# PEER expert sum shared between TensorE and VectorE through an SBUF side accumulator, with the sub-key table moved into the arena and reloaded for every block

A Trainium2 kernel in raw Bass, reviewed for correctness before it was run.

## The reference

~~~python
import jax, jax.numpy as jnp
from jax import lax
import numpy as np
D_MODEL = 1024
BATCH = 1
SEQ = 512
DEPTH = 2
N_MIXERS = 2
N_A_LAYERS = (DEPTH + 1) // 2
N_B_LAYERS = DEPTH // 2
RMS_EPS = 1e-6
GLA_HEADS = 4
GLA_DK = D_MODEL // 2 // GLA_HEADS
GLA_DV = D_MODEL // GLA_HEADS
GLA_GATE_RANK = 16
GLA_TAU = 16.0
GLA_CHUNK = 64
GLA_IN = 2 * GLA_HEADS * GLA_DK + 2 * GLA_HEADS * GLA_DV + GLA_GATE_RANK
SWA_HEAD_DIM = 64
SWA_Q_HEADS = D_MODEL // SWA_HEAD_DIM
SWA_KV_HEADS = 2
SWA_GROUP = SWA_Q_HEADS // SWA_KV_HEADS
SWA_WINDOW = 128
SWA_BLOCK = 128
ROPE_THETA = 500000.0
ROPE_DIM = SWA_HEAD_DIM // 4
SWA_IN = (SWA_Q_HEADS + 2 * SWA_KV_HEADS) * SWA_HEAD_DIM
PEER_HEADS = 8
PEER_N_KEYS = 128
PEER_N_EXPERTS = PEER_N_KEYS * PEER_N_KEYS
PEER_QDIM = 128
PEER_HALF = PEER_QDIM // 2
PEER_TOPK = 16
PEER_TOKEN_BLOCK = 128
kernel_name = "hybrid_gla_swa_peer_trunk"
def rms_norm(t, gain):
    t32 = t.astype(jnp.float32)
    y = t32 * lax.rsqrt(jnp.mean(t32 * t32, axis=-1, keepdims=True) + RMS_EPS)
    return (y * gain.astype(jnp.float32)).astype(t.dtype)
def gla_mixer(h, w_in, w_alpha, b_alpha, norm_gain, w_out):
    B, S, _ = h.shape
    H, dk, dv, C = GLA_HEADS, GLA_DK, GLA_DV, GLA_CHUNK
    proj = h @ w_in
    q, k, v, r, lr = jnp.split(proj, [H * dk, 2 * H * dk, 2 * H * dk + H * dv, 2 * H * dk + 2 * H * dv], axis=-1)
    log_a = jax.nn.log_sigmoid((lr @ w_alpha + b_alpha).astype(jnp.float32)) / GLA_TAU
    nc = S // C
    def to_chunks(t, d):
        return t.astype(jnp.float32).reshape(B, nc, C, H, d).transpose(1, 0, 3, 2, 4)
    qc = to_chunks(q, dk) * (dk ** -0.5)
    kc = to_chunks(k, dk)
    vc = to_chunks(v, dv)
    gc = to_chunks(log_a, dk)
    causal = jnp.tril(jnp.ones((C, C), dtype=bool))
    def step(state, xs):
        qb, kb, vb, gb = xs
        b = jnp.cumsum(gb, axis=-2)
        b_last = b[..., -1:, :]
        q_dec = qb * jnp.exp(b)
        k_inv = kb * jnp.exp(-b)
        attn = jnp.where(causal, jnp.einsum('bhid,bhjd->bhij', q_dec, k_inv), 0.0)
        o = jnp.einsum('bhij,bhjv->bhiv', attn, vb) + jnp.einsum('bhid,bhdv->bhiv', q_dec, state)
        k_fwd = kb * jnp.exp(b_last - b)
        state = jnp.exp(b_last[..., 0, :])[..., None] * state + jnp.einsum('bhjd,bhjv->bhdv', k_fwd, vb)
        return state, o
    s0 = jnp.zeros((B, H, dk, dv), jnp.float32)
    _, o = lax.scan(step, s0, (qc, kc, vc, gc))
    o = o.transpose(1, 0, 3, 2, 4).reshape(B, S, H, dv)
    o = rms_norm(o, norm_gain).reshape(B, S, H * dv)
    o = o * jax.nn.silu(r.astype(jnp.float32))
    return o.astype(h.dtype) @ w_out
def apply_partial_rotary(t, cos, sin):
    half = ROPE_DIM // 2
    t32 = t.astype(jnp.float32)
    x1, x2, rest = t32[..., :half], t32[..., half:ROPE_DIM], t32[..., ROPE_DIM:]
    rot = jnp.concatenate([x1 * cos - x2 * sin, x2 * cos + x1 * sin, rest], axis=-1)
    return rot.astype(t.dtype)
def swa_mixer(h, positions, w_in, b_in, q_gain, k_gain, sinks, w_out, b_out):
    B, S, _ = h.shape
    Hq, Hkv, G, hd, BLK = SWA_Q_HEADS, SWA_KV_HEADS, SWA_GROUP, SWA_HEAD_DIM, SWA_BLOCK
    proj = h @ w_in + b_in
    q, k, v = jnp.split(proj, [Hq * hd, (Hq + Hkv) * hd], axis=-1)
    q = rms_norm(q.reshape(B, S, Hq, hd), q_gain)
    k = rms_norm(k.reshape(B, S, Hkv, hd), k_gain)
    v = v.reshape(B, S, Hkv, hd)
    inv_freq = ROPE_THETA ** (-jnp.arange(0, ROPE_DIM, 2, dtype=jnp.float32) / ROPE_DIM)
    ang = positions.astype(jnp.float32)[..., None] * inv_freq
    cos, sin = jnp.cos(ang)[:, :, None, :], jnp.sin(ang)[:, :, None, :]
    q = apply_partial_rotary(q, cos, sin)
    k = apply_partial_rotary(k, cos, sin)
    nb = S // BLK
    qb = q.reshape(B, nb, BLK, Hkv, G, hd)
    def with_prev(t):
        t = t.reshape(B, nb, BLK, Hkv, hd)
        prev = jnp.pad(t[:, :-1], ((0, 0), (1, 0), (0, 0), (0, 0), (0, 0)))
        return jnp.concatenate([prev, t], axis=2)
    kk, vv = with_prev(k), with_prev(v)
    scores = jnp.einsum('bnqhgd,bnkhd->bhgnqk', qb, kk).astype(jnp.float32) * (hd ** -0.5)
    rel = jnp.arange(BLK)[:, None] + BLK - jnp.arange(2 * BLK)[None, :]
    band = (rel >= 0) & (rel < SWA_WINDOW)
    key_pos = jnp.arange(nb)[:, None] * BLK + jnp.arange(2 * BLK)[None, :] - BLK
    mask = band[None] & (key_pos >= 0)[:, None, :]
    scores = jnp.where(mask, scores, -jnp.inf)
    sink = sinks.astype(jnp.float32).reshape(Hkv, G)[None, :, :, None, None]
    m = jnp.maximum(scores.max(axis=-1), sink)
    p = jnp.exp(scores - m[..., None])
    denom = p.sum(axis=-1) + jnp.exp(sink - m)
    p = p / denom[..., None]
    o = jnp.einsum('bhgnqk,bnkhd->bnqhgd', p.astype(vv.dtype), vv).reshape(B, S, Hq * hd)
    return o @ w_out + b_out
def peer_ffn(h, w_q, sub_keys, u, v):
    B, S, D = h.shape
    T = B * S
    K, BLK = PEER_TOPK, PEER_TOKEN_BLOCK
    xt = h.reshape(T // BLK, BLK, D)
    def block(xb):
        q = (xb @ w_q).reshape(BLK, PEER_HEADS, PEER_QDIM)
        s1 = jnp.einsum('thd,hkd->thk', q[..., :PEER_HALF], sub_keys[:, 0]).astype(jnp.float32)
        s2 = jnp.einsum('thd,hkd->thk', q[..., PEER_HALF:], sub_keys[:, 1]).astype(jnp.float32)
        v1, i1 = lax.top_k(s1, K)
        v2, i2 = lax.top_k(s2, K)
        cand = (v1[..., :, None] + v2[..., None, :]).reshape(BLK, PEER_HEADS, K * K)
        sc, ci = lax.top_k(cand, K)
        e = jnp.take_along_axis(i1, ci // K, axis=-1) * PEER_N_KEYS + jnp.take_along_axis(i2, ci % K, axis=-1)
        g = jax.nn.softmax(sc, axis=-1)
        ue = u[e]
        ve = v[e]
        a = jax.nn.gelu(jnp.einsum('thkd,td->thk', ue, xb).astype(jnp.float32), approximate=False) * g
        return jnp.einsum('thk,thkd->td', a.astype(xb.dtype), ve)
    return lax.map(block, xt).reshape(B, S, D)
def setup_inputs(seed: int = 0) -> dict:
    key = jax.random.key(seed)
    ks = jax.random.split(key, 20)
    f32 = jnp.float32
    D = D_MODEL
    def w(k, shape, fan_in):
        return jax.random.normal(k, shape, f32) * (fan_in ** -0.5)
    def gain(k, shape):
        return 1.0 + 0.02 * jax.random.normal(k, shape, f32)
    return {
        "x": jax.random.normal(ks[0], (BATCH, SEQ, D), f32),
        "positions": jnp.broadcast_to(jnp.arange(SEQ, dtype=jnp.int32), (BATCH, SEQ)),
        "ln_mix": gain(ks[1], (DEPTH, D)),
        "ln_ffn": gain(ks[2], (DEPTH, D)),
        "gla_w_in": w(ks[3], (N_A_LAYERS, D, GLA_IN), D),
        "gla_w_alpha": w(ks[4], (N_A_LAYERS, GLA_GATE_RANK, GLA_HEADS * GLA_DK), GLA_GATE_RANK),
        "gla_b_alpha": 0.1 * jax.random.normal(ks[5], (N_A_LAYERS, GLA_HEADS * GLA_DK), f32),
        "gla_norm": gain(ks[6], (N_A_LAYERS, GLA_HEADS, GLA_DV)),
        "gla_w_out": w(ks[7], (N_A_LAYERS, GLA_HEADS * GLA_DV, D), GLA_HEADS * GLA_DV),
        "swa_w_in": w(ks[8], (N_B_LAYERS, D, SWA_IN), D),
        "swa_b_in": 0.02 * jax.random.normal(ks[9], (N_B_LAYERS, SWA_IN), f32),
        "swa_q_norm": gain(ks[10], (N_B_LAYERS, SWA_HEAD_DIM)),
        "swa_k_norm": gain(ks[11], (N_B_LAYERS, SWA_HEAD_DIM)),
        "swa_sinks": 0.5 * jax.random.normal(ks[12], (N_B_LAYERS, SWA_Q_HEADS), f32),
        "swa_w_out": w(ks[13], (N_B_LAYERS, SWA_Q_HEADS * SWA_HEAD_DIM, D), SWA_Q_HEADS * SWA_HEAD_DIM),
        "swa_b_out": 0.02 * jax.random.normal(ks[14], (N_B_LAYERS, D), f32),
        "peer_w_q": w(ks[15], (DEPTH, D, PEER_HEADS * PEER_QDIM), D),
        "peer_keys": w(ks[16], (DEPTH, PEER_HEADS, 2, PEER_N_KEYS, PEER_HALF), PEER_HALF),
        "peer_u": w(ks[17], (DEPTH, PEER_N_EXPERTS, D), D),
        "peer_v": w(ks[18], (DEPTH, PEER_N_EXPERTS, D), D),
    }
def reference(x, positions, ln_mix, ln_ffn, gla_w_in, gla_w_alpha, gla_b_alpha, gla_norm, gla_w_out,
              swa_w_in, swa_b_in, swa_q_norm, swa_k_norm, swa_sinks, swa_w_out, swa_b_out,
              peer_w_q, peer_keys, peer_u, peer_v):
    h = x
    for layer in range(DEPTH):
        j = layer // N_MIXERS
        hn = rms_norm(h, ln_mix[layer])
        if layer % N_MIXERS == 0:
            mix = gla_mixer(hn, gla_w_in[j], gla_w_alpha[j], gla_b_alpha[j], gla_norm[j], gla_w_out[j])
        else:
            mix = swa_mixer(hn, positions, swa_w_in[j], swa_b_in[j], swa_q_norm[j], swa_k_norm[j],
                            swa_sinks[j], swa_w_out[j], swa_b_out[j])
        h = h + mix
        h = h + peer_ffn(rms_norm(h, ln_ffn[layer]), peer_w_q[layer], peer_keys[layer], peer_u[layer], peer_v[layer])
    return h
_drawn_inputs = setup_inputs
def setup_inputs(seed=0):
    import zlib
    import numpy as np
    out = dict(_drawn_inputs(seed))
    spreads = {}
    factors = {'ln_ffn': 8.0,
     'gla_norm': 5.104,
     'swa_b_in': 3.134,
     'swa_q_norm': 8.0,
     'swa_k_norm': 8.0,
     'swa_sinks': 148.375,
     'swa_b_out': 3.37,
     'peer_w_q': 3.1,
     'peer_keys': 3.089,
     'peer_u': 3.403,
     'peer_v': 3.084}
    for name, (base, spread) in spreads.items():
        noise = np.random.default_rng([zlib.crc32(name.encode()), seed]).standard_normal(out[name].shape)
        drawn = base * np.exp(spread * noise) if base else spread * noise
        out[name] = __import__('jax').numpy.asarray(drawn.astype(out[name].dtype))
    for name, factor in factors.items():
        out[name] = (out[name] * factor).astype(out[name].dtype)
    return out
~~~

## The kernel before

This version passed the check below.

Parts that the change does not touch are left out, as marked.

~~~python
from contextlib import ExitStack
import numpy as np
import concourse.bass as bass
from concourse import mybir
F32 = mybir.dt.float32
U32 = mybir.dt.uint32
I32 = mybir.dt.int32
ALU = mybir.AluOpType
ACT = mybir.ActivationFunctionType
AX = mybir.AxisListType.X
P = 128
D = 1024
SEQ = 512
BLOCKS = SEQ // P
KT = D // P
EPS = 1e-6
HEADS_A, DK, DV, CHUNK, RANK, TAU = 4, 128, 256, 64, 16, 16.0
HEADS_Q, HEADS_KV, HD, WINDOW = 16, 2, 64, 128
GROUP = HEADS_Q // HEADS_KV
ROPE_HALF = HD // 4 // 2
THETA = 500000.0
HEADS_P, KEYS, HALF, TOPK = 8, 128, 64, 16
EXPERTS = KEYS * KEYS
PICKS = HEADS_P * TOPK
SLOTS = 8
ROUNDS = PICKS // SLOTS
STAGES = 2 * BLOCKS
STRIP = 256
STRIPS = (20, 13)
RESIDENT = 8
STREAMED = tuple(s - RESIDENT for s in STRIPS)
FREED = ([None, None, None, "r", None, None, None, "y", None, "pq0", None, "pq1"],
         ["y", None, "pq0", None, "pq1"])
GAIN_AT = (6, 2)
BEAT = 2
BEATS = PICKS // BEAT
AT = {
    "gla": {"sq": 4, "var": 4, "h": 5, "hT": 6, "q0": 8, "lr": 9, "q1": 9, "k0": 10, "k1": 12, "alpha": 10,
            "absx": 13, "ln": 14, "b": 14, "decay": 14, "qd": 16, "v0": 15, "v1": 16, "v2": 18, "v3": 19, "v": 21,
            "attn": 21, "mask": 22, "r0": 22, "r1": 23, "r2": 24, "upd": 25, "r3": 26, "silu": 27, "state0": 29,
            "o0": 30, "o1": 34, "state1": 36, "osqrt": 36, "o": 36, "oT": 36, "out0": 39, "out1": 40, "out2": 42,
            "out3": 43, "x2": 46, "var2": 47, "h2": 47, "h2T": 47, "pq0": 47, "pq1": 47, "pqa": 47, "sca": 48,
            "pq2": 49, "pq3": 52, "pqb": 54, "scb": 55, "topa0": 48, "topa1": 49, "topa2": 52, "cana0": 53,
            "cana1": 54, "cana2": 55, "expa": 55, "keya0": 56, "keya1": 57, "topb0": 57, "topb1": 57, "topb2": 57,
            "canb0": 60, "canb1": 61, "canb2": 62, "expb": 62, "keyb0": 63, "keyb1": 63},
    "swa": {"sq": 3, "var": 3, "h": 4, "hT": 4, "q0": 5, "q1": 6, "q2": 7, "q3": 8, "kv": 9, "qsq": 11, "qvar": 11,
# ... lines 47 to 52 left out
LOWEST = -3.0e38
HIDDEN = -1e30
SELECT = {
    "pe": ["h2T", "pq0", "scores0", "pq1", "scores1"],
    "act": ["sq2", "sqrt2", "h2T", "pq0", "pq1", "gexp0", "gexp1"],
    "dve": ["x2", "var2", "h2", "gshift0", "experts0", "gshift1", "experts1"],
}
EVENTS = {
    "gla": {
        "pe": ["hT", "q", "lr", "k", "alpha", "v", "attn", "kfT", "upd", "r", "o", "oT", "y"] + SELECT["pe"],
        "act": ["sq", "sqrt", "hT", "lr", "exp", "ln", "decay", "v", "kf", "silu", "osq", "osqrt", "oT"]
# ... lines 64 to 73 left out
}
class Prep:
    def __init__(self, kind, p):
        self.kind, self.p = kind, p
        self.layer = 0 if kind == "gla" else 1
    def value(self, engine, event):
        names = EVENTS[self.kind][engine]
# ... lines 81 to 86 left out
    def slot_uses(self, n):
        slot = n % 2
        per = [(STREAMED[l] + 1 - slot) // 2 for l in (0, 1)]
        return self.p * per[self.layer] + (n // 2 + 1 + (0 if self.layer == 0 else BLOCKS * per[0]))
def alone(eng, passed):
    eng.sem_inc(passed, 1)
class Steps:
    def __init__(self, eng, sem, passed):
# ... lines 95 to 107 left out
def build(nc, x, positions, gain_mix, gain_ffn, strips0, strips1, w_lr, w_alpha, b_alpha, gla_gain,
          b_in, b_out, qk_gain, sinks, keys0, keys1, uv0, uv1, out):
    strips = (strips0, strips1)
    tables = (uv0, uv1)
    h1 = nc.dram_tensor("h1", [SEQ, D], F32, kind="Internal").ap()
    with ExitStack() as ctx:
        def sb(name, shape, dt=F32):
            return ctx.enter_context(nc.sbuf_tensor(name, shape, dt))
        def sem(name):
            return ctx.enter_context(nc.semaphore(name))
        ring = sb("ring", [P, SLOTS, 2 * D])
        pick_now = sb("pick_now", [P, 2, SLOTS], U32)
        pick = sb("pick", [P, BLOCKS * PICKS], U32)
        gate = sb("gate", [P, BLOCKS * PICKS])
        h_now = sb("h_now", [P, D])
        dots = sb("dots", [P, SLOTS])
        gelu = sb("gelu", [P, SLOTS])
        coef = sb("coef", [P, SLOTS])
        diag = sb("diag", [P, 4, P])
        resident = sb("resident", [P, RESIDENT, KT, STRIP])
        stream = sb("stream", [P, 2, KT, STRIP])
        arena = sb("arena", [P, 8192])
        xc = sb("xc", [P, D])
        actT = sb("actT", [P, KT, P])
        past = sb("past", [P, D])
        keysT = sb("keysT", [P, HEADS_P, KEYS])
        ident = sb("ident", [P, P])
        causal = sb("causal", [P, P])
        band = sb("band", [P, 2 * P])
        ones = sb("ones", [1, P])
        scan_keep = sb("scan_keep", [P, P])
        iota16 = sb("iota16", [P, TOPK])
        gmix = sb("gmix", [P, 2, KT])
        wlr = sb("wlr", [P, KT, RANK])
        balpha = sb("balpha", [P, HEADS_A])
# ... lines 143 to 151 left out
        acc = ctx.enter_context(nc.psum_tensor("acc", [P, D], F32))
        ps = ctx.enter_context(nc.psum_tensor("ps", [P, 6, 512], F32))
        got = [sem(f"got{s}") for s in range(SLOTS)]
        used = [sem(f"used{s}") for s in range(SLOTS)]
        picks_copied = sem("picks_copied")
        started = sem("started")
        dotted = sem("dotted")
        gelued = sem("gelued")
        weighed = sem("weighed")
        diag_ready = sem("diag_ready")
        seeded = sem("seeded")
        acc_taken = sem("acc_taken")
        stored = sem("stored")
        h_taken = sem("h_taken")
        said = {"pe": sem("pe_said"), "act": sem("act_said"), "dve": sem("dve_said")}
        own = {"pe": sem("pe_step"), "act": sem("act_step"), "dve": sem("dve_step"), "pool": sem("pool_step")}
        passed = {e: sem(e + "_passed") for e in own}
        x_loaded = sem("x_loaded")
        gain_loaded = sem("gain_loaded")
        small_loaded = sem("small_loaded")
        bias_loaded = sem("bias_loaded")
# ... lines 173 to 176 left out
        consts_late = sem("consts_late")
        keys_loaded = sem("keys_loaded")
        consts_made = sem("consts_made")
        consts_act = sem("consts_act")
        consts_dve = sem("consts_dve")
        N_CONST_LOADS, N_CONST_LATE = 3, 4
        N_CONST_MADE = 14
        def area(lo, *dims):
            n = int(np.prod(dims))
            v = arena[:, lo:lo + n]
            if len(dims) == 2:
                return v.rearrange("p (a b) -> p a b", a=dims[0])
            if len(dims) == 3:
                return v.rearrange("p (a b c) -> p a b c", a=dims[0], b=dims[1])
            return v
        y_sb = area(0, D)
        h_next = area(5 * D, D)
# ... lines 194 to 221 left out
        s_o = area(6400, HEADS_Q, HD)
        bias_in = arena[0:1, 6400:7680]
        bias_out = arena[0:1, 4096:5120]
        s_rope = area(7424, 4, HEADS_Q + HEADS_KV, ROPE_HALF)
        pqT = area(0, HEADS_P, P)
        c_rest = area(1024, HEADS_P, KEYS)
        cand = area(2048, HEADS_P // 2, TOPK, TOPK)
        cand_rest = area(3072, HEADS_P // 2, TOPK * TOPK)
        onehot = area(4096, HEADS_P // 2 * TOPK, TOPK)
        top = area(6144, 2 * HEADS_P, TOPK)
        topi = area(6400, 2 * HEADS_P, TOPK).bitcast(U32)
        topf = area(6656, 2 * HEADS_P, TOPK)
        best = area(6912, HEADS_P, TOPK)
        besti = area(7040, HEADS_P, TOPK).bitcast(U32)
        ab = area(7168, 2, HEADS_P, TOPK).bitcast(U32)
        abf = area(7424, 2, HEADS_P, TOPK)
        ef = area(7680, 2, HEADS_P, TOPK)
        gsm = area(7936, 2, HEADS_P)
        state0 = past[:, 0:D].rearrange("p (h v) -> p h v", h=HEADS_A)
        kT = past[:, 0:2 * 2 * P].rearrange("p (h t) -> p h t", h=HEADS_KV)
        vv = past[:, 4 * P:6 * P].rearrange("p (b n) -> p b n", b=2)
        def two_banks(a, b):
            return ps[:, a:b + 1, :].rearrange("p a n -> p (a n)")
        def said_by(eng, who, prep, event):
            eng.wait_ge(said[who], prep.value(who, event))
        def before(prep):
            if isinstance(prep.p, int) and prep.layer == 1:
                return Prep("gla", BLOCKS - 1)
            return Prep(prep.kind, prep.p - 1)
        def weight(prep, n):
            if n < RESIDENT:
                return resident[:, n]
            return stream[:, (n - RESIDENT) % 2]
        def out0(prep):
            return 12 if prep.layer == 0 else 5
        def pq0(prep):
            return 16 if prep.layer == 0 else 9
        def beside(eng, anchor, half, prep_parts):
            per = SLOTS // BEAT
            done = 0
            def serve(until):
                nonlocal done
                while done < until:
                    r, beat = divmod(done, per)
                    if beat == 0 and until - done >= 2 * per:
                        n = (until - done) // per
                        alone(eng, anchor)
                        with eng.Fori(r, r + n) as rr:
                            half(rr, 0, per)
                        done += n * per
                    else:
                        n = min(per - beat, until - done)
                        half(r, beat, n)
                        done += n
            for beat in prep_parts:
                serve(beat)
            serve(BEATS)
        block = ctx.enter_context(nc.Block())
        @block.sync
        def _(sp):
            def freed(prep, n):
                event = FREED[prep.layer][n]
                if event is None:
                    sp.wait_ge(strip_used, prep.strips_used(n))
                else:
                    said_by(sp, "pe", prep, event)
            def load_block(prep):
                first = isinstance(prep.p, int)
                src = x if prep.layer == 0 else h1
                stage = prep.p + BLOCKS * prep.layer
                if not (first and prep.layer == 0):
                    sp.wait_ge(seeded, stage)
                if prep.layer == 1:
                    sp.wait_ge(stored, prep.p * 16 + 17)
                sp.dma_start(xc[:], src[bass.ds(prep.p * P, P), :]).then_inc(x_loaded, 16)
                if not (first and prep.layer == 0):
                    said_by(sp, "dve", before(prep), "experts1")
                if prep.layer == 0:
                    sp.dma_start(walpha, w_alpha).then_inc(small_loaded, 16)
                else:
                    sp.dma_start(bias_in, b_in).then_inc(small_loaded, 16)
                if first and prep.layer == 1:
                    said_by(sp, "pe", Prep("gla", BLOCKS - 1), "scores1")
                    sp.dma_start(keysT[:], keys1).then_inc(keys_loaded, 16)
            def load_kept(prep):
                if isinstance(prep.p, int):
                    for n in range(RESIDENT):
                        sp.dma_start(resident[:, n].rearrange("p k c -> p (k c)"), strips[prep.layer][n])\
                          .then_inc(res_loaded[n], 16)
            def load_streamed(prep):
                first = isinstance(prep.p, int)
                for n in range(STREAMED[prep.layer]):
                    if n == 2 and first and prep.layer == 0:
                        sp.dma_start(keysT[:], keys0).then_inc(keys_loaded, 16)
                    if n == GAIN_AT[prep.layer]:
                        said_by(sp, "pe", prep, "oT")
                        sp.dma_start(ffn_gain, gain_ffn[prep.layer:prep.layer + 1, :]).then_inc(gain_loaded, 16)
                        if prep.layer == 1:
                            sp.dma_start(bias_out, b_out).then_inc(bias_loaded, 16)
                    if n >= 2:
                        freed(prep, n - 2)
                    elif not (first and prep.layer == 0):
                        last = STREAMED[before(prep).layer] - 1
                        freed(before(prep), last if last % 2 == n else last - 1)
                    sp.dma_start(stream[:, n % 2].rearrange("p k c -> p (k c)"),
                                 strips[prep.layer][RESIDENT + n]).then_inc(slot_loaded[n % 2], 16)
            def preps(prep):
                load_block(prep)
                load_kept(prep)
                load_streamed(prep)
            def close(s, layer):
                sp.wait_ge(acc_taken, s * 2 + 3)
                dst = h1 if layer == 0 else out
                sp.dma_start(dst[bass.ds((s - layer * BLOCKS) * P, P), :], y_sb).then_inc(stored, 16)
            load_block(Prep("gla", 0))
            for dst, src in ((gmix[:], gain_mix), (wlr[:], w_lr), (balpha[:], b_alpha)):
                sp.dma_start(dst, src).then_inc(consts_loaded, 16)
            load_kept(Prep("gla", 0))
            for dst, src in ((ggla[:], gla_gain),
                             (gqk[:].rearrange("p a d -> p (a d)"), qk_gain.to_broadcast([P, 2 * HD])),
                             (sink[:], sinks.to_broadcast([P, HEADS_Q])), (posi, positions)):
                sp.dma_start(dst, src).then_inc(consts_late, 16)
            load_streamed(Prep("gla", 0))
            with sp.Fori(0, BLOCKS - 1) as s:
                preps(Prep("gla", s + 1))
                close(s, 0)
            preps(Prep("swa", 0))
            close(BLOCKS - 1, 0)
            with sp.Fori(BLOCKS, STAGES - 1) as s:
                preps(Prep("swa", s - (BLOCKS - 1)))
                close(s, 1)
            close(STAGES - 1, 1)
            sp.wait_ge(stored, 16 * STAGES + 1)
        @block.gpsimd
        def _(pool):
            step = Steps(pool, own["pool"], passed["pool"])
            made = [0]
            def const(ins):
                made[0] += 1
                ins.then_inc(consts_made, 1)
                pool.wait_ge(consts_made, made[0])
            const(pool.memset(ident[:], 0.0))
            const(pool.affine_select(out=ident[:], in_=ident[:], compare_op=ALU.not_equal, fill=1.0, base=0,
                                     pattern=[[-1, P]], channel_multiplier=1))
            const(pool.memset(causal[:], 1.0))
# ... lines 367 to 386 left out
            for i in range(SLOTS):
                pool.memset(pick_now[:, 0, i:i + 1], 0).then_inc(used[i], 1)
            pool.memset(pick_now[:, 1, :], 0).then_inc(started, 1)
            def stage(s, prep, layer):
                for part in range(2):
# ... lines 392 to 394 left out
                    with pool.Fori(part * ROUNDS // 4, (part + 1) * ROUNDS // 4) as pair:
                        for half in range(2):
# ... lines 397 to 402 left out
                            for i in range(SLOTS):
                                pool.wait_ge(used[i], n + 1)
                                alone(pool, passed["pool"])
                                pool.indirect_dma_start(
# ... lines 407 to 415 left out
        def _(dve):
# ... lines 417 to 433 left out
            def normed(prep, at):
# ... lines 435 to 439 left out
                say(prep, "h", dve.tensor_scalar(hn.rearrange("p k t -> p (k t)"), xc[:], r, None, ALU.mult))
            def gla(prep, at):
                step.restart()
                yield from normed(prep, at)
# ... lines 444 to 511 left out
            def swa(prep, at):
# ... lines 513 to 516 left out
                NH = HEADS_Q + HEADS_KV
# ... lines 518 to 612 left out
            def choose(prep, at, part, heads):
# ... lines 614 to 638 left out
                step.settle()
                for half in range(2):
                    rows = slice(half * HEADS_P + heads[0], half * HEADS_P + heads[-1] + 1)
                    step.mark(dve.tensor_copy(topf[:, rows], topi[:, rows]))
                flat = cand.rearrange("p h a b -> p h (a b)")
                for i, h in enumerate(heads):
                    step.mark(dve.tensor_tensor(
                        cand[:, i],
                        top[:, h, :].rearrange("p (a o) -> p a o", o=1).to_broadcast([P, TOPK, TOPK]),
                        top[:, HEADS_P + h, :].rearrange("p (o b) -> p o b", o=1).to_broadcast([P, TOPK, TOPK]),
                        ALU.add))
                step.settle()
                for i, h in enumerate(heads):
                    step.mark(dve.max(best[:, h, 0:8], flat[:, i]))
                yield at["can" + letter + "1"]
                step.settle()
# ... lines 655 to 659 left out
                for i, h in enumerate(heads):
                    step.mark(dve.max(best[:, h, 8:16], cand_rest[:, i]))
                step.settle()
                for i, h in enumerate(heads):
                    step.mark(dve.max_index(besti[:, h, 8:16], best[:, h, 8:16], cand_rest[:, i]))
                say(prep, f"gshift{part}", dve.tensor_tensor(
                    ef[:, 0, hs], best[:, hs], best[:, hs, 0:1].to_broadcast([P, n_h, TOPK]), ALU.subtract))
                yield at["key" + letter + "0"]
# ... lines 668 to 670 left out
                step.settle()
                step(dve.tensor_copy(abf[:, :, hs], ab[:, :, hs]))
                said_by(dve, "act", prep, f"gexp{part}")
                step(dve.tensor_reduce(gsm[:, 0, hs], ef[:, 1, hs], AX, ALU.add))
                step(dve.reciprocal(gsm[:, 1, hs], gsm[:, 0, hs]))
                cols = bass.ds(prep.p * PICKS + part * (PICKS // 2), PICKS // 2)
                step(dve.tensor_tensor(
                    gate[:, cols].rearrange("p (h k) -> p h k", h=n_h), ef[:, 1, hs],
                    gsm[:, 1, hs].rearrange("p (h o) -> p h o", o=1).to_broadcast([P, n_h, TOPK]), ALU.mult))
                for half in range(2):
                    for h in heads:
                        step.mark(dve.tensor_tensor(
                            onehot[:, h % 4 * TOPK:(h % 4 + 1) * TOPK, :],
                            abf[:, half, h, :].rearrange("p (k o) -> p k o", o=1).to_broadcast([P, TOPK, TOPK]),
                            iota16[:].rearrange("p (o j) -> p o j", o=1).to_broadcast([P, TOPK, TOPK]),
                            ALU.is_equal))
                    step.settle()
                    for h in heads:
                        o = onehot[:, h % 4 * TOPK:(h % 4 + 1) * TOPK, :]
                        step.mark(dve.tensor_tensor(
                            o, o, topf[:, half * HEADS_P + h, :].rearrange("p (o j) -> p o j", o=1).to_broadcast(
                                [P, TOPK, TOPK]), ALU.mult))
                    step.settle()
                    step(dve.tensor_reduce(ef[:, half, hs].rearrange("p h k -> p (h k)"), onehot, AX,
                                           ALU.add))
                    if half == 0:
                        yield at["key" + letter + "1"]
                step(dve.scalar_tensor_tensor(ef[:, 0, hs], ef[:, 0, hs], float(KEYS), ef[:, 1, hs], ALU.mult,
                                              ALU.add))
                say(prep, f"experts{part}", dve.tensor_copy(pick[:, cols],
                                                           ef[:, 0, hs].rearrange("p h k -> p (h k)")))
            def preps(prep):
                return (gla if prep.kind == "gla" else swa)(prep, AT[prep.kind])
            def take_h(s):
                dve.wait_ge(dotted, s * PICKS + 1)
                dve.tensor_copy(h_now[:], h_next).then_inc(h_taken, 1)
                dve.wait_ge(h_taken, s + 1)
            def serve(s):
                def part(r, beat, n):
                    for i in range(beat * BEAT, (beat + n) * BEAT):
                        dve.wait_ge(got[i], (s * ROUNDS + r) * 16 + 16)
                        dve.tensor_tensor_reduce(ring[:, i, 0:D], ring[:, i, 0:D], h_now[:], 1.0, 0.0, ALU.mult,
                                                 ALU.add, dots[:, i:i + 1]).then_inc(dotted, 1)
                return part
            def angles():
                dve.wait_ge(consts_late, 16 * N_CONST_LATE)
                step(dve.tensor_copy(posf, posi))
                for b in range(BLOCKS):
                    step.mark(dve.tensor_scalar(angle[:, 0, b, :], invf, posf[:, b:b + 1], None, ALU.mult))
                step.settle()
                TWO_PI = 2.0 * np.pi
                c1 = 6.28125
                c2 = float(np.float32(TWO_PI - c1) - np.float32(TWO_PI - c1) % np.float32(2.0 ** -20))
                c3 = float(TWO_PI - c1 - c2)
                ROUND = 1.5 * 2.0 ** 23
                PI = 3.1415925
                for w, turn in ((1, 0.0), (2, 0.25)):
                    a, k = angle[:, w], angle[:, 3]
                    step(dve.tensor_scalar(k, angle[:, 0], 1.0 / TWO_PI, turn, ALU.mult, ALU.add))
                    step(dve.tensor_scalar(k, k, ROUND, None, ALU.add))
                    step(dve.tensor_scalar(k, k, ROUND, None, ALU.subtract))
                    step(dve.scalar_tensor_tensor(a, k, -c1, angle[:, 0], ALU.mult, ALU.add))
                    step(dve.scalar_tensor_tensor(a, k, -c2, a, ALU.mult, ALU.add))
                    step(dve.scalar_tensor_tensor(a, k, -c3, a, ALU.mult, ALU.add))
                    step(dve.tensor_scalar(a, a, turn * TWO_PI, PI, ALU.add, ALU.min))
                    step.mark(dve.tensor_scalar(a, a, -PI, None, ALU.max))
                    step.settle()
                dve.memset(dots[:], 0.0).then_inc(consts_dve, 1)
            def stage(s, prep):
                take_h(s)
                beside(dve, passed["dve"], serve(s), preps(prep) if prep else ())
            dve.wait_ge(consts_made, N_CONST_MADE)
            dve.sem_inc(dotted, 1)
            for beat in preps(Prep("gla", 0)):
                if beat == AT["gla"]["absx"]:
                    angles()
                if beat == AT["gla"]["qd"]:
                    dve.wait_ge(consts_act, 2)
            with dve.Fori(0, BLOCKS - 1) as s:
                stage(s, Prep("gla", s + 1))
            stage(BLOCKS - 1, Prep("swa", 0))
            with dve.Fori(BLOCKS, STAGES - 1) as s:
                stage(s, Prep("swa", s - (BLOCKS - 1)))
            stage(STAGES - 1, None)
        @block.scalar
        def _(act):
# ... lines 757 to 762 left out
            def turned(prep, event, gain=None):
                said_by(act, "pe", prep, event)
                if gain is None:
                    say(act.activation(actT[:].rearrange("p k t -> p (k t)"), two_banks(0, 1), ACT.Copy))
                    return
                for k in range(KT):
                    src = ps[:, k // 4, (k % 4) * P:(k % 4 + 1) * P]
# ... lines 770 to 774 left out
            def normed(prep, at):
# ... lines 776 to 781 left out
                turned(prep, "hT", gmix[:, prep.layer])
            def gla(prep, at):
                step.restart()
                yield from normed(prep, at)
# ... lines 786 to 866 left out
            def select(prep, at):
# ... lines 868 to 874 left out
                for b in range(2):
                    yield at["pq" + "ab"[b]]
                    said_by(act, "pe", prep, f"pq{b}")
                    say(act.activation(pqT[:, 4 * b:4 * b + 4, :], ps[:, 2 + b, :].rearrange(
                        "p (h t) -> p h t", h=4), ACT.Copy))
                for part in range(2):
                    yield at["exp" + "ab"[part]]
                    hs = slice(part * HEADS_P // 2, (part + 1) * HEADS_P // 2)
                    said_by(act, "dve", prep, f"gshift{part}")
                    say(act.activation(ef[:, 1, hs], ef[:, 0, hs], ACT.Exp))
            def preps(prep):
                return (gla if prep.kind == "gla" else swa)(prep, AT[prep.kind])
            def serve(s):
                def part(r, beat, n):
                    for i in range(beat * BEAT, (beat + n) * BEAT):
                        at = (s * ROUNDS + r) * SLOTS + i
                        act.wait_ge(dotted, at + 2)
                        act.activation(gelu[:, i:i + 1], dots[:, i:i + 1], ACT.Gelu).then_inc(gelued, 1)
                        act.wait_ge(gelued, at + 1)
                        col = (s * ROUNDS + r) * SLOTS + (i - layer[0] * BLOCKS * PICKS)
                        act.activation(coef[:, i:i + 1], gate[:, bass.ds(col, 1)], ACT.Copy,
                                       scale=gelu[:, i:i + 1]).then_inc(weighed, 1)
                        act.wait_ge(weighed, at + 1)
                        if i >= 4:
                            act.wait_ge(used[i - 4], s * ROUNDS + r + 2)
                        else:
                            act.wait_ge(used[i + 4], s * ROUNDS + r + 1)
                        act.activation(diag[:, i % 4, :], ident[:], ACT.Copy,
                                       scale=coef[:, i:i + 1]).then_inc(diag_ready, 1)
                return part
            def close(s, prep):
                if prep:
                    said_by(act, "pe", prep, "scores1")
                act.wait_ge(used[SLOTS - 1], s * ROUNDS + (ROUNDS + 1))
                act.wait_ge(stored, s * 16 + 1)
                for b in range(2):
                    act.activation(y_sb[:, b * 512:(b + 1) * 512], acc[:, b * 512:(b + 1) * 512],
                                   ACT.Copy).then_inc(acc_taken, 1)
            def stage(s, prep):
                beside(act, passed["act"], serve(s), preps(prep) if prep else ())
                close(s, prep)
            act.sem_inc(acc_taken, 1)
            act.sem_inc(stored, 1)
            layer = [0]
            for beat in preps(Prep("gla", 0)):
                if beat == AT["gla"]["ln"]:
                    act.wait_ge(consts_dve, 1)
                    for dst, w in ((sinb, 1), (cosb, 2)):
                        act.activation(dst[:], angle[:, w].rearrange("p b j -> p (b j)"),
                                       ACT.Sin).then_inc(consts_act, 1)
            with act.Fori(0, BLOCKS - 1) as s:
                stage(s, Prep("gla", s + 1))
            stage(BLOCKS - 1, Prep("swa", 0))
            layer[0] = 1
            with act.Fori(BLOCKS, STAGES - 1) as s:
                stage(s, Prep("swa", s - (BLOCKS - 1)))
            stage(STAGES - 1, None)
        @block.tensor
        def _(pe):
# ... lines 934 to 937 left out
            def turn(src):
                for k in range(KT):
                    i = pe.transpose(ps[:, k // 4, (k % 4) * P:(k % 4 + 1) * P], src[:, k, :], ident[:])
                say(i)
            def strip(prep, n):
# ... lines 943 to 947 left out
                return weight(prep, n)
            def left(prep, n, bank, side):
                w = strip(prep, n)
                for c in range(2):
# ... lines 952 to 964 left out
            def normed(prep, at):
# ... lines 966 to 969 left out
                turn(hn)
            def gla(prep, at):
                yield from normed(prep, at)
                yield at["q0"]
# ... lines 974 to 1035 left out
            def swa(prep, at):
# ... lines 1037 to 1052 left out
                for g in range(4):
# ... lines 1054 to 1067 left out
                    for j in range(4):
                        for b in range(2):
                            m = 2 * j + b
                            i = pe.transpose(ps[:, 2 + m // 4, (m % 4) * P:(m % 4 + 1) * P],
                                             s_p[g % 2][:, j, b * P:(b + 1) * P], ident[:])
                    say(i)
                    yield at[f"g{g}"] + 4
# ... lines 1075 to 1088 left out
            def select(prep, at):
                n0 = out0(prep)
                for n in range(4):
                    yield at[f"out{n}"]
                    said_by(pe, "act", prep, "oT")
                    bias = bias_out[:, n * STRIP:(n + 1) * STRIP] if prep.layer else None
                    if prep.layer and n == 0:
                        pe.wait_ge(bias_loaded, prep.p * 16 + 16)
                    i = right(prep, n0 + n, two_banks(4, 5)[:, n * STRIP:(n + 1) * STRIP], bias)
                    if n0 + n >= RESIDENT and n < 3:
                        used_up(i)
                    if n == 2:
                        pe.wait_ge(gain_loaded, (prep.p + prep.layer * BLOCKS) * 16 + 16)
                        for b in range(2):
                            pe.matmul(ps[:, 2 + b, :], ones[0:1, :], ffn_gain[:, b * 512:(b + 1) * 512],
                                      start=True, stop=True)
                say(i)
                yield at["h2T"]
                said_by(pe, "dve", prep, "h2")
                turn(h_next.rearrange("p (k t) -> p k t", k=KT))
                yield at["pq0"]
                said_by(pe, "act", prep, "h2T")
                pe.wait_ge(keys_loaded, 16 * (prep.layer + 1))
                for b in range(2):
                    yield at[f"pq{2 * b}"]
                    used_up(left(prep, pq0(prep) + 2 * b, 2 + b, 0))
                    yield at[f"pq{2 * b + 1}"]
                    say(left(prep, pq0(prep) + 2 * b + 1, 2 + b, 1))
                    yield at["sc" + "ab"[b]]
                    said_by(pe, "act", prep, f"pq{b}")
                    for h in range(4 * b, 4 * b + 4):
                        for half in range(2):
                            rows = slice(half * HALF, (half + 1) * HALF)
                            i = pe.matmul(ps[:, 4 * half + b, (h % 4) * KEYS:(h % 4 + 1) * KEYS],
                                          pqT[rows, h, :], keysT[rows, h, :], start=True, stop=True)
                    say(i)
            def preps(prep):
                return (gla if prep.kind == "gla" else swa)(prep, AT[prep.kind])
            def serve(s):
                def part(r, beat, n):
                    for i in range(beat * BEAT, (beat + n) * BEAT):
                        pe.wait_ge(diag_ready, (s * ROUNDS + r) * SLOTS + (i + 1))
                        for b in range(2):
                            m = pe.matmul(acc[:, b * 512:(b + 1) * 512], diag[:, i % 4, :],
                                          ring[:, i, D + b * 512:D + (b + 1) * 512], start=False, stop=True,
                                          skip_group_check=True)
                        m.then_inc(used[i], 1)
                return part
            def seed(s, prep):
                pe.wait_ge(acc_taken, s * 2 + 1)
                said_by(pe, "dve", prep, "x2")
                for b in range(2):
                    m = pe.matmul(acc[:, b * 512:(b + 1) * 512], ident[:], xc[:, b * 512:(b + 1) * 512],
                                  start=True, stop=True)
                m.then_inc(seeded, 1)
            def stage(s, mine, prep):
                seed(s, mine)
                beside(pe, passed["pe"], serve(s), preps(prep) if prep else ())
            pe.wait_ge(consts_made, N_CONST_MADE)
            pe.wait_ge(consts_loaded, 16 * N_CONST_LOADS)
            for _ in preps(Prep("gla", 0)):
                pass
            with pe.Fori(0, BLOCKS - 1) as s:
                stage(s, Prep("gla", s), Prep("gla", s + 1))
            stage(BLOCKS - 1, Prep("gla", BLOCKS - 1), Prep("swa", 0))
            with pe.Fori(BLOCKS, STAGES - 1) as s:
                stage(s, Prep("swa", s - BLOCKS), Prep("swa", s - (BLOCKS - 1)))
            stage(STAGES - 1, Prep("swa", BLOCKS - 1), None)
def in_strips(w):
    n = w.shape[1] // STRIP
    return w.reshape(KT, P, n, STRIP).transpose(2, 1, 0, 3).reshape(n, P, KT * STRIP)
def kernel(x, positions, ln_mix, ln_ffn, gla_w_in, gla_w_alpha, gla_b_alpha, gla_norm, gla_w_out, swa_w_in, swa_b_in,
           swa_q_norm, swa_k_norm, swa_sinks, swa_w_out, swa_b_out, peer_w_q, peer_keys, peer_u, peer_v):
# ... lines 1162 to 1168 left out
    wide = HEADS_A * (2 * DK + 2 * DV)
    keys = a["keys"].transpose(0, 2, 4, 1, 3).reshape(2, P, HEADS_P, KEYS)
    arrays = {
        "in_x": a["x"][0],
# ... lines 1173 to 1192 left out
    args = [nc.dram_tensor(k, v.shape, mybir.dt.from_np(v.dtype), kind="ExternalInput").ap()
            for k, v in arrays.items()]
    out = nc.dram_tensor("out_0", [SEQ, D], F32, kind="ExternalOutput").ap()
# ... lines 1196 to 1199 left out
~~~

## The change

In rounds 0 to 13 of each stage, ring slots 3 and 7 leave the diagonal-matmul path. VectorE multiplies their value rows by `coef` and adds them into a new SBUF tile `side`; TensorE adds `side` to `acc` with two identity matmuls, one per 512-column half, at the start of round 15. This takes a quarter of the matmuls in those rounds off TensorE, and their diagonals off ScalarE. To make room for `side`, `keysT` gives up its own buffer and shares the arena columns of `onehot`, so the table is loaded again for each block once the output projection is done.

~~~diff
--- before.py
+++ after.py
@@ -31,10 +31,18 @@
 STREAMED = tuple(s - RESIDENT for s in STRIPS)
 FREED = ([None, None, None, "r", None, None, None, "y", None, "pq0", None, "pq1"],
          ["y", None, "pq0", None, "pq1"])
 GAIN_AT = (6, 2)
+KEYS_AT = tuple(f.index("y") + 2 for f in FREED)
 BEAT = 2
 BEATS = PICKS // BEAT
+VECTOR = ((3, 7),) * 14 + ((),) * 2
+TENSOR = tuple(tuple(i for i in range(SLOTS) if i not in v) for v in VECTOR)
+FOLD_AT = 15
+def turns(upto, r0, of):
+    return sum(len(p) for p in of[:r0]) + (upto - r0) * len(of[r0])
+TENSOR_TURNS = sum(len(p) for p in TENSOR)
+VECTOR_TURNS = sum(len(p) for p in VECTOR)
 AT = {
     "gla": {"sq": 4, "var": 4, "h": 5, "hT": 6, "q0": 8, "lr": 9, "q1": 9, "k0": 10, "k1": 12, "alpha": 10,
             "absx": 13, "ln": 14, "b": 14, "decay": 14, "qd": 16, "v0": 15, "v1": 16, "v2": 18, "v3": 19, "v": 21,
             "attn": 21, "mask": 22, "r0": 22, "r1": 23, "r2": 24, "upd": 25, "r3": 26, "silu": 27, "state0": 29,
@@ -123,15 +131,15 @@
         dots = sb("dots", [P, SLOTS])
         gelu = sb("gelu", [P, SLOTS])
         coef = sb("coef", [P, SLOTS])
         diag = sb("diag", [P, 4, P])
+        side = sb("side", [P, D])
         resident = sb("resident", [P, RESIDENT, KT, STRIP])
         stream = sb("stream", [P, 2, KT, STRIP])
         arena = sb("arena", [P, 8192])
         xc = sb("xc", [P, D])
         actT = sb("actT", [P, KT, P])
         past = sb("past", [P, D])
-        keysT = sb("keysT", [P, HEADS_P, KEYS])
         ident = sb("ident", [P, P])
         causal = sb("causal", [P, P])
         band = sb("band", [P, 2 * P])
         ones = sb("ones", [1, P])
@@ -159,8 +167,10 @@
         gelued = sem("gelued")
         weighed = sem("weighed")
         diag_ready = sem("diag_ready")
         seeded = sem("seeded")
+        side_cleared = sem("side_cleared")
+        side_folded = sem("side_folded")
         acc_taken = sem("acc_taken")
         stored = sem("stored")
         h_taken = sem("h_taken")
         said = {"pe": sem("pe_said"), "act": sem("act_said"), "dve": sem("dve_said")}
@@ -227,8 +237,9 @@
         c_rest = area(1024, HEADS_P, KEYS)
         cand = area(2048, HEADS_P // 2, TOPK, TOPK)
         cand_rest = area(3072, HEADS_P // 2, TOPK * TOPK)
         onehot = area(4096, HEADS_P // 2 * TOPK, TOPK)
+        keysT = area(4096, HEADS_P, KEYS)
         top = area(6144, 2 * HEADS_P, TOPK)
         topi = area(6400, 2 * HEADS_P, TOPK).bitcast(U32)
         topf = area(6656, 2 * HEADS_P, TOPK)
         best = area(6912, HEADS_P, TOPK)
@@ -262,17 +273,20 @@
             def serve(until):
                 nonlocal done
                 while done < until:
                     r, beat = divmod(done, per)
-                    if beat == 0 and until - done >= 2 * per:
-                        n = (until - done) // per
+                    n = 0
+                    if beat == 0:
+                        while done + (n + 1) * per <= until and VECTOR[r + n] == VECTOR[r] and (not n or FOLD_AT not in (r, r + n)):
+                            n += 1
+                    if n >= 2:
                         alone(eng, anchor)
                         with eng.Fori(r, r + n) as rr:
-                            half(rr, 0, per)
+                            half(rr, r, 0, per)
                         done += n * per
                     else:
                         n = min(per - beat, until - done)
-                        half(r, beat, n)
+                        half(r, r, beat, n)
                         done += n
             for beat in prep_parts:
                 serve(beat)
             serve(BEATS)
@@ -299,21 +313,16 @@
                 if prep.layer == 0:
                     sp.dma_start(walpha, w_alpha).then_inc(small_loaded, 16)
                 else:
                     sp.dma_start(bias_in, b_in).then_inc(small_loaded, 16)
-                if first and prep.layer == 1:
-                    said_by(sp, "pe", Prep("gla", BLOCKS - 1), "scores1")
-                    sp.dma_start(keysT[:], keys1).then_inc(keys_loaded, 16)
             def load_kept(prep):
                 if isinstance(prep.p, int):
                     for n in range(RESIDENT):
                         sp.dma_start(resident[:, n].rearrange("p k c -> p (k c)"), strips[prep.layer][n])\
                           .then_inc(res_loaded[n], 16)
             def load_streamed(prep):
                 first = isinstance(prep.p, int)
                 for n in range(STREAMED[prep.layer]):
-                    if n == 2 and first and prep.layer == 0:
-                        sp.dma_start(keysT[:], keys0).then_inc(keys_loaded, 16)
                     if n == GAIN_AT[prep.layer]:
                         said_by(sp, "pe", prep, "oT")
                         sp.dma_start(ffn_gain, gain_ffn[prep.layer:prep.layer + 1, :]).then_inc(gain_loaded, 16)
                         if prep.layer == 1:
@@ -324,8 +333,10 @@
                         last = STREAMED[before(prep).layer] - 1
                         freed(before(prep), last if last % 2 == n else last - 1)
                     sp.dma_start(stream[:, n % 2].rearrange("p k c -> p (k c)"),
                                  strips[prep.layer][RESIDENT + n]).then_inc(slot_loaded[n % 2], 16)
+                    if n == KEYS_AT[prep.layer]:
+                        sp.dma_start(keysT, (keys0, keys1)[prep.layer]).then_inc(keys_loaded, 16)
             def preps(prep):
                 load_block(prep)
                 load_kept(prep)
                 load_streamed(prep)
@@ -676,8 +687,9 @@
                 cols = bass.ds(prep.p * PICKS + part * (PICKS // 2), PICKS // 2)
                 step(dve.tensor_tensor(
                     gate[:, cols].rearrange("p (h k) -> p h k", h=n_h), ef[:, 1, hs],
                     gsm[:, 1, hs].rearrange("p (h o) -> p h o", o=1).to_broadcast([P, n_h, TOPK]), ALU.mult))
+                said_by(dve, "pe", prep, "scores1")
                 for half in range(2):
                     for h in heads:
                         step.mark(dve.tensor_tensor(
                             onehot[:, h % 4 * TOPK:(h % 4 + 1) * TOPK, :],
@@ -704,14 +716,30 @@
             def take_h(s):
                 dve.wait_ge(dotted, s * PICKS + 1)
                 dve.tensor_copy(h_now[:], h_next).then_inc(h_taken, 1)
                 dve.wait_ge(h_taken, s + 1)
+                dve.wait_ge(side_folded, s + 1)
+                dve.memset(side[:], 0.0).then_inc(side_cleared, 1)
+                dve.wait_ge(side_cleared, s + 1)
             def serve(s):
-                def part(r, beat, n):
+                def part(r, r0, beat, n):
+                    mine = VECTOR[r0]
+                    def add(i):
+                        dve.wait_ge(weighed, (s * ROUNDS + r) * SLOTS + (i + 1))
+                        if i == mine[0]:
+                            dve.wait_ge(used[mine[-1]], s * ROUNDS + (r + 1))
+                        else:
+                            dve.wait_ge(used[mine[mine.index(i) - 1]], s * ROUNDS + (r + 2))
+                        dve.scalar_tensor_tensor(side[:], ring[:, i, D:2 * D], coef[:, i:i + 1], side[:], ALU.mult,
+                                                 ALU.add).then_inc(used[i], 1)
                     for i in range(beat * BEAT, (beat + n) * BEAT):
                         dve.wait_ge(got[i], (s * ROUNDS + r) * 16 + 16)
                         dve.tensor_tensor_reduce(ring[:, i, 0:D], ring[:, i, 0:D], h_now[:], 1.0, 0.0, ALU.mult,
                                                  ALU.add, dots[:, i:i + 1]).then_inc(dotted, 1)
+                        if i - 1 in mine and i > beat * BEAT:
+                            add(i - 1)
+                    if i in mine:
+                        add(i)
                 return part
             def angles():
                 dve.wait_ge(consts_late, 16 * N_CONST_LATE)
                 step(dve.tensor_copy(posf, posi))
@@ -740,8 +768,9 @@
                 take_h(s)
                 beside(dve, passed["dve"], serve(s), preps(prep) if prep else ())
             dve.wait_ge(consts_made, N_CONST_MADE)
             dve.sem_inc(dotted, 1)
+            dve.sem_inc(side_folded, 1)
             for beat in preps(Prep("gla", 0)):
                 if beat == AT["gla"]["absx"]:
                     angles()
                 if beat == AT["gla"]["qd"]:
@@ -884,21 +913,23 @@
                     say(act.activation(ef[:, 1, hs], ef[:, 0, hs], ACT.Exp))
             def preps(prep):
                 return (gla if prep.kind == "gla" else swa)(prep, AT[prep.kind])
             def serve(s):
-                def part(r, beat, n):
+                def part(r, r0, beat, n):
                     for i in range(beat * BEAT, (beat + n) * BEAT):
                         at = (s * ROUNDS + r) * SLOTS + i
                         act.wait_ge(dotted, at + 2)
                         act.activation(gelu[:, i:i + 1], dots[:, i:i + 1], ACT.Gelu).then_inc(gelued, 1)
                         act.wait_ge(gelued, at + 1)
                         col = (s * ROUNDS + r) * SLOTS + (i - layer[0] * BLOCKS * PICKS)
                         act.activation(coef[:, i:i + 1], gate[:, bass.ds(col, 1)], ACT.Copy,
                                        scale=gelu[:, i:i + 1]).then_inc(weighed, 1)
+                        if i not in TENSOR[r0]:
+                            continue
                         act.wait_ge(weighed, at + 1)
-                        if i >= 4:
+                        if i - 4 in TENSOR[r0]:
                             act.wait_ge(used[i - 4], s * ROUNDS + r + 2)
-                        else:
+                        elif i < 4:
                             act.wait_ge(used[i + 4], s * ROUNDS + r + 1)
                         act.activation(diag[:, i % 4, :], ident[:], ACT.Copy,
                                        scale=coef[:, i:i + 1]).then_inc(diag_ready, 1)
                 return part
@@ -1107,9 +1138,9 @@
                 said_by(pe, "dve", prep, "h2")
                 turn(h_next.rearrange("p (k t) -> p k t", k=KT))
                 yield at["pq0"]
                 said_by(pe, "act", prep, "h2T")
-                pe.wait_ge(keys_loaded, 16 * (prep.layer + 1))
+                pe.wait_ge(keys_loaded, (prep.p + prep.layer * BLOCKS) * 16 + 16)
                 for b in range(2):
                     yield at[f"pq{2 * b}"]
                     used_up(left(prep, pq0(prep) + 2 * b, 2 + b, 0))
                     yield at[f"pq{2 * b + 1}"]
@@ -1124,17 +1155,28 @@
                     say(i)
             def preps(prep):
                 return (gla if prep.kind == "gla" else swa)(prep, AT[prep.kind])
             def serve(s):
-                def part(r, beat, n):
+                def part(r, r0, beat, n):
+                    if beat == 0 and r0 == FOLD_AT:
+                        fold(s)
                     for i in range(beat * BEAT, (beat + n) * BEAT):
-                        pe.wait_ge(diag_ready, (s * ROUNDS + r) * SLOTS + (i + 1))
+                        if i not in TENSOR[r0]:
+                            continue
+                        pe.wait_ge(diag_ready, turns(r, r0, TENSOR) + (s * TENSOR_TURNS + TENSOR[r0].index(i) + 1))
                         for b in range(2):
                             m = pe.matmul(acc[:, b * 512:(b + 1) * 512], diag[:, i % 4, :],
                                           ring[:, i, D + b * 512:D + (b + 1) * 512], start=False, stop=True,
                                           skip_group_check=True)
                         m.then_inc(used[i], 1)
                 return part
+            def fold(s):
+                last = max(r for r in range(ROUNDS) if VECTOR[r])
+                pe.wait_ge(used[VECTOR[last][-1]], s * ROUNDS + (last + 2))
+                for b in range(2):
+                    m = pe.matmul(acc[:, b * 512:(b + 1) * 512], ident[:], side[:, b * 512:(b + 1) * 512],
+                                  start=False, stop=True, skip_group_check=True)
+                m.then_inc(side_folded, 1)
             def seed(s, prep):
                 pe.wait_ge(acc_taken, s * 2 + 1)
                 said_by(pe, "dve", prep, "x2")
                 for b in range(2):
~~~

## The check

The check is the build for the chip, then a run in the instruction-level simulator with its race detector on. The run must end, and the outputs must be finite and agree with the reference within bounds. The ways it can end:

A. it passes
B. a data race: two accesses to the same memory (SBUF, PSUM or DRAM) that nothing orders, a PSUM bank conflict among them
C. a semaphore race: a wait that different increments can meet, or an increment or clear that is not ordered with a wait and can change what the wait sees
D. deadlock or hang: instructions wait on each other for ever, whether the build finds the cycle, the simulator stops, or the run times out
E. NaN or inf turns up in an output or on the way
F. wrong values: finite, but they differ from the reference by more than the check allows
G. a read of memory that was never written or still holds another tile's data, or an access out of bounds
H. the build refuses the kernel: no space, an operand or instruction that the hardware rules do not allow, or a check of the builder such as low-precision accumulation
I. the chip stops the program with an error

## The review, before the run

**`side`.** DVE clears it in `take_h` after `dve.wait_ge(side_folded, s + 1)`, then waits for `side_cleared`.
- Each add waits for the one before it: slot 3 on `used[7] >= s*16+r+1`, slot 7 on `used[3] >= s*16+r+2`.
- PE folds after `used[7] >= s*16+15`, which is exactly the value after DVE's round 13 add.
- The DVE seed plus one PE increment per stage matches `s + 1`. Safe.

**Single fold.** The grouping test stops round 14 from merging with 15, so `r0 == FOLD_AT` with `beat == 0` occurs once per stage. ACT's close waits for `used[7] >= s*16+17`. PE raises that after the fold, because round 15 is all TensorE.

**`used[3]` and `used[7]` have two producers.** DVE raises them in rounds 0 to 13, PE in 14 and 15. Successive increments are chained: `used` → Pool → gather → `got` → DVE dot → `dotted` → ACT → DVE or PE. There is one increment per round, so Pool's `n + 1` still holds.

**Counts.** `diag_ready` rises 14·6 + 2·8 = 100 times per stage. `turns` gives 6·r up to r=14, then 84 and 92, plus `s*100`. `weighed` still rises for every pick, because `continue` follows it.

**`diag`.** Vector rounds use columns 0 to 2. Slots 4 to 6 wait for `used[0..2]` of this round, slots 0 to 2 for `used[4..6]` of the last. Round 14 slot 3 waits on a DVE-made `used[7]`, but the earlier PE read of `diag[3]` precedes it through the same chain.

**`coef`, `dots`, ring.** DVE's add waits for `weighed`, so ACT has read `dots[i]` and the in-place dot has finished. ACT rewrites `coef[i]` only after the next gather of that slot, which waited for the add.

**Each add happens once.** Slots 3 and 7 end a beat. In a full round, add(3) follows dot 4 and add(7) follows the loop. In a split round, the test `i > beat * BEAT` prevents a second add.

**`keysT` at arena 4096–5119.** It overlaps `onehot` and `bias_out`.
- The load follows `freed(prep, n - 2)`, which at `KEYS_AT` = (9, 2) is PE's `y`. The reads of `bias_out` are over by then.
- DVE waits for `scores1` before writing `onehot`.
- There are eight loads, and PE waits for 16 through 128.
- The load precedes any streamed strip that waits for `pq0`, so SP forms no cycle.
- The output of ACT's `sq2` is not visible. It would race only if it used these columns.

**Space and operands.** `side` takes 4 KiB per partition and `keysT` gives back 4 KiB. All new operands are fp32 from partition 0. The PSUM group starts in `seed`, and the fold uses `start=False`.

**Least trusted: deadlock through the beat schedule.** DVE now waits for ACT while serving. If DVE says an event after Y beats and ACT waits for it after X beats, X must reach 2·floor(Y/2) while Y ≤ 56. Before, the ring allowed about four beats of lag.
- PE may trail by two beats, since ACT can run about four picks ahead of it.
- GLA, taking each ACT wait at its like-named beat: `var` 4/4, `b`/`decay` 14/14, `osqrt`/`o` 36/36 and `var2` 47/47 hold. `gshift0` is said after beat 55, when only vector picks up to beat 54 are needed, and ACT waits at `expa` 55.
- The early wait for `scores1` needs `scb` ≤ `keya0`: 55 ≤ 56 in GLA.
- The SWA table and its `g` offsets are hidden. The same dependency order very likely gives monotone beats there, but this is not closed by a visible line.

**Numerics.** Only the fp32 summation order changes.

Chances: A 74%, B 6%, C 3%, D 10%, E 1%, F 3%, G 1%, H 2%, I 0%.

Forecast: A

## The result

The version passed the check. It also gave the right result on a Trainium2 chip.

## Why

The pass and the correct chip output show that the ordering held on the runs made. The lines below give the reason. The slips named are worked out from the code and were not run.

**The accumulator `side`.** Each add reads and rewrites the whole tile, so consecutive adds must be ordered even on one engine. Slot 3 in round r waits for `used[7] >= s*16+r+1`, and slot 7 waits for `used[3] >= s*16+r+2`. Those values are reached by the preceding add, or, for slot 3 in round 0, by the end of the stage before (in stage 0, by Pool's initial increment). The clear in `take_h` sits between `dve.wait_ge(side_folded, s + 1)` and `dve.wait_ge(side_cleared, s + 1)`. Without the first wait the memset could overtake the fold's read.

**The fold.** `last` is 13, so PE waits for `used[7] >= s*16+15`: one initial increment, 16 for each earlier stage, and 14 for rounds 0 to 13. It cannot read before the last add.

The fold is emitted only for `r0 == FOLD_AT`, so round 15 must not be swallowed by a loop that starts at round 14. The test `FOLD_AT not in (r, r + n)` prevents that. In GLA preparation PE's last yield is `scb` at beat 55. After beat 56, rounds 14 and 15 have equal `VECTOR` entries and would merge with `r0 = 14`. Stage 0 on PE would then hold no fold. DVE, entering stage 1 later, would wait in `take_h` for `side_folded >= 2`, which nothing would raise.

**Two producers of `used[3]` and `used[7]`.** DVE raises them in rounds 0 to 13 and PE in 14 and 15. A later increment needs the slot gathered again, which needs Pool's wait on the earlier increment. The count stays at one per slot per round, so the waits of Pool and of ACT's `close` keep their meaning.

**`diag_ready`.** ACT raises it only for picks in `TENSOR`: 14·6 + 2·8 = 100 per stage. PE's `turns` gives 6r up to round 14, then 84 and 92, above `s * TENSOR_TURNS`. Keeping the old formula of 128 per stage would have made PE wait for values that are never reached.

**The shared columns.** `keysT` lies at arena 4096 to 5119, where `onehot` and SWA's `bias_out` also lie.
- `KEYS_AT` is 9 and 2. There SP has just passed `freed(prep, n - 2)`, which is `y`, so PE has finished with `bias_out`.
- The block before has finished with `onehot`, because `load_block` waits for `experts1` of `before(prep)`.
- PE waits for `keys_loaded`, 16 per block over eight blocks.
- DVE waits for `scores1` before writing `onehot`. Without that line, part 0 could overwrite key rows that `scores1` still needs, since part 0 otherwise needs only `scores0`.
- The load stands before the streamed strip that waits for `pq0`. PE passes its key wait before `pq0`, so SP and PE cannot block each other there.

**The beat schedule.** DVE now waits for `weighed`, so it depends on ACT while serving. In GLA, `gshift0` is said after 55 beats, which needs vector picks only through beat 54, and ACT has served 55 when it waits. The new wait for `scores1` comes at beat 56, and PE issues those matmuls at 55.

**Not settled.** Most of the SWA beat table and several arena writers are not printed, so for them the evidence is that the run ended and the race detector stayed silent. No timing is shown, so no gain in speed is established.

## On a chip

A simulator pass does not by itself show how the chip's own pipeline behaves. The Trainium skill's page "VectorE: DVE Perf Modes" reports stale reads on trn2 between back-to-back VectorE instructions with no semaphore, and the waits on `used` and `side_cleared` cover that for `side`. The chip gave the right result here, but how often it was run is not shown.

## The review in hindsight

The forecast was right. The deciding steps were the counted ones: the fold threshold `s*16+15`, the 100 increments of `diag_ready` per stage, and the note that the "grouping test stops round 14 from merging with 15". The first two tie a wait to a value that is reached exactly when the data is ready, and the third keeps one fold in every stage.

The review put its doubt in the beat schedule, which is where the change adds a dependency of DVE on ACT. It worked the GLA numbers and said plainly that the SWA table could not be closed.

One gap is real though harmless. For `keysT` it closed the order against `bias_out` and against this block's `onehot`, but did not state what keeps a new load behind the `onehot` of the block before. The line is in `load_block`: `said_by(sp, "dve", before(prep), "experts1")`.

## What to carry to other kernels

When part of an accumulation moves to another engine, recount every semaphore that counted one event per item, and check that a semaphore with two producers still has each increment ordered behind the last. When a once-per-stage action hangs on a round number, check that loop grouping cannot absorb that round. When a resident table moves into shared scratch, find the ordering line at both ends: after the last use of the old contents before each load, and after the last read of the table before scratch is written again.
